# A two-layer trunk: sequence mixing, cross-attention, convolutional feed-forward, with norms

A Trainium2 kernel in Tile, and a series of changes to it. Each change is traced through the code, then its result is given.

The residual stream lies in eight SBUF tiles `xT`, one per 128 features, and each phase (mixing, cross-attention, feed-forward, state-space mixing) reads them through a `Norm` (the first mixing reads the transposed `x` in PSUM instead) and adds its result back. Most weight chunks come in by DMA through the `Stream` object `W`, are split into a high and a low float32r part, and enter PSUM through the three matmuls of `mm3`. `W` is a queue: `cols` appends chunks, and `sproj` and `v_steps` call `W.take()` for the next one, so the order of queueing must equal the order of use. SBUF tiles share slots by tag (`t`, `xq`, `qk`, `wr`), while most phases draw PSUM tiles from one pool of eight `ps` slots. Tile derives the semaphores from the tile accesses, and inside `tc.manual_schedule()` the code's order is kept, so the call lists given to `seq` fix what stands ahead of what.

## The inputs

The reference program's inputs, by name, type and shape:

~~~text
x: float32 [1, 512, 1024]
mem: float32 [1, 256, 1024]
norm_mix: float32 [2, 1024]
norm_xattn: float32 [2, 1024]
norm_ffn: float32 [2, 1024]
norm_mem: float32 [1024]
norm_final: float32 [1024]
ab_w_in: float32 [1, 1024, 2048]
pool_w: float32 [1, 4, 128, 128]
pool_scale: float32 [1, 512]
ab_w_out: float32 [1, 1024, 1024]
ssm_w_in: float32 [1, 1024, 1024]
ssm_lam_re: float32 [1, 64, 64]
ssm_lam_im: float32 [1, 64, 64]
ssm_log_dt: float32 [1, 64]
ssm_b_re: float32 [1, 64, 64, 16]
ssm_b_im: float32 [1, 64, 64, 16]
ssm_c_re: float32 [1, 64, 16, 64]
ssm_c_im: float32 [1, 64, 16, 64]
ssm_d: float32 [1, 1024]
ssm_w_glu: float32 [1, 1024, 2048]
xa_w_q: float32 [2, 1024, 1024]
xa_w_kv: float32 [2, 1024, 2048]
xa_w_o: float32 [2, 1024, 1024]
ffn_w_up: float32 [2, 1024, 5632]
ffn_conv_w: float32 [2, 3, 5632]
ffn_conv_b: float32 [2, 5632]
ffn_w_down: float32 [2, 2816, 1024]
~~~

## The kernel

This version passes the check below. Parts that the changes do not touch are left out, as marked.

~~~python
import math
from contextlib import ExitStack, contextmanager
import concourse.bass as bass
import concourse.tile as tile
from concourse import mybir
from concourse._compat import with_exitstack
F32 = mybir.dt.float32
F32R = mybir.dt.float32r
I32 = mybir.dt.int32
BF16 = mybir.dt.bfloat16
AF = mybir.ActivationFunctionType
ALU = mybir.AluOpType
AX = mybir.AxisListType
S = 512
D = 1024
KD = D // 128
DFF = 2816
NF = DFF // 128
NH = NF // 2
MEM = 256
EPS = 1e-6
WINS = (2, 4, 8, 16)
C_ID = 0
C_EDGE = 128
C_TRI = 192
C_HALF = 320
C_K = 192
C_W = 832
# ... lines 29 to 53 left out
):
    nc = tc.nc
    V, A, G, T = nc.vector, nc.scalar, nc.gpsimd, nc.tensor
    PSUM = bass.MemoryType.PSUM
    cst = ctx.enter_context(tc.tile_pool(name="cst", bufs=1))
    xp = ctx.enter_context(tc.tile_pool(name="xp", bufs=1))
    wp = ctx.enter_context(tc.tile_pool(name="wp", bufs=4))
    tp = ctx.enter_context(tc.tile_pool(name="tp", bufs=32))
    np_ = ctx.enter_context(tc.tile_pool(name="np", bufs=1))
    dr = ctx.enter_context(tc.tile_pool(name="dr", bufs=1, space=bass.MemoryType.DRAM))
    np_.tile([128, 32], F32, tag="pad", name="pad")
    pools = {}
    @contextmanager
    def banks(**n):
        pools.clear()
        with ExitStack() as st:
            for k, v in n.items():
                pools[k] = st.enter_context(tc.tile_pool(name="ps" + k, bufs=v, space=PSUM, reuse_waits="tile"))
            yield
    def psA(name="psA"):
        if "X" in pools:
            return psX(name)
        return pools["A"].tile([128, 512], F32, tag="ps", name=name)
    def psX(name):
        return pools["X"].tile([128, 512], F32, tag="ps", name=name)
    def psB(name="psB"):
        if "X" in pools:
            return psX(name)
        return pools["B"].tile([128, 512], F32, tag="ps", name=name)
    def psC(name="psC"):
        if "X" in pools:
            return psX(name)
        return pools["C"].tile([128, 512], F32, tag="ps", name=name)
    def ttile(name, dt=F32R):
        return tp.tile([128, 512], dt, tag="t", name=name)
    def region(name):
        return tc.tile_pool(name=name, bufs=1, reuse_waits="tile")
    def copy_hi(o, i):
        A.activation(out=o, in_=i, func=AF.Copy)
    def sub_lo(o, i, hi):
        V.tensor_tensor(out=o, in0=i, in1=hi.bitcast(F32), op=ALU.subtract)
    def wchunk(ap):
        p, a, b = ap.shape
        n = a * b
        raw = wp.tile([128, 512], F32, tag="wr", name="wr")
        hi = wp.tile([128, 512], F32R, tag="wh", name="wh")
        lo = wp.tile([128, 512], F32R, tag="wl", name="wl")
# ... lines 101 to 114 left out
    class Stream:
        RAW = 3
# ... lines 117 to 120 left out
        def add(self, ap, kind=0):
            self.todo.append((ap, kind))
        def cols(self, w, m, k0=0, nk=KD, kinds=(0,)):
            i = 0
            while nk:
                n = min(4, nk)
                self.add(w[k0 * 128:(k0 + n) * 128, m * 128:(m + 1) * 128].rearrange("(k p) c -> p k c", p=128),
                         kinds[i % len(kinds)])
                k0 += n
                nk -= n
                i += 1
        def load(self, n=None):
            while self.todo and len(self.raws) < (self.RAW if n is None else n):
                ap, kind = self.todo.pop(0)
                p, a, b = ap.shape
                raw = wp.tile([128, 512], F32, tag="wr", name="wr")
                nc.sync.dma_start(out=raw[:, :a * b].rearrange("p (a b) -> p a b", a=a), in_=ap)
                self.raws.append((raw, a, b, kind))
        def fill(self):
            self.load()
            while self.raws:
                raw, a, b, kind = self.raws[0]
                live = sum(1 for r in self.ready if r[2] == kind) + (self.cur == kind)
                if live >= self.cap[kind]:
                    break
                self.raws.pop(0)
                n = a * b
                hi, lo = (ttile("wth"), ttile("wtl")) if kind else (
                    wp.tile([128, 512], F32R, tag="wh", name="wh"), wp.tile([128, 512], F32R, tag="wl", name="wl"))
                copy_hi(hi[:, :n], raw[:, :n])
                sub_lo(lo[:, :n], raw[:, :n], hi[:, :n])
                self.ready.append((hi[:, :n].rearrange("p (a b) -> p a b", a=a),
                                   lo[:, :n].rearrange("p (a b) -> p a b", a=a), kind))
                self.load()
# ... lines 155 to 160 left out
    W = Stream()
    def sproj(ps, acts, n=512, first=True, last=True):
        k, nk = 0, len(acts)
        while k < nk:
            hi, lo = W.take()
            for q in range(hi.shape[1]):
                mm3(ps, hi[:, q, :], lo[:, q, :], acts[k][0][:, :n], acts[k][1][:, :n],
                    first and k == 0, last and k == nk - 1)
                k += 1
    def mm3(ps, lh, ll, rh, rl, first, last):
        T.matmul(ps, lhsT=lh, rhs=rh, start=first, stop=False)
        T.matmul(ps, lhsT=lh, rhs=rl, start=False, stop=False)
        T.matmul(ps, lhsT=ll, rhs=rh, start=False, stop=last)
    def proj(ps, w, acts, n=512):
        for k in range(len(acts)):
            mm3(ps, w[k][0], w[k][1], acts[k][0][:, :n], acts[k][1][:, :n],
                k == 0, k == len(acts) - 1)
    def tr(o, i, kk=128):
        T.transpose(o, i, ident[:kk, :kk])
    bk = ExitStack()
    bk.enter_context(banks(X=8))
    cs = cst.tile([128, C_K], F32, name="cs")
    ident = cs[:, C_ID:C_ID + 128]
    ones = cst.tile([128, 128], F32, name="ones")
    xT = [xp.tile([128, S], F32, name=f"xT{m}") for m in range(KD)]
    gl = [(norm_mix, 16), (norm_xattn, 16), (norm_ffn, 16), (norm_mem, 8), (norm_final, 8), (pool_scale, 4)]
    goff = [sum(n for _, n in gl[:q]) for q in range(len(gl))]
    NG = sum(n for _, n in gl)
    gcols = cst.tile([128, NG], F32, name="gcols")
    ccols = cst.tile([128, 352], F32, name="ccols")
    def gcol(idx, layer, m):
        c = goff[idx] + layer * KD + m
        return gcols[:, c:c + 1]
# ... lines 194 to 199 left out
    def rsqrt_cols(v, n, name):
        y = np_.tile([128, 4], F32, tag="rc", bufs=3, name=name)
        i = np_.tile([128, 4], I32, tag="rci", bufs=2, name="rci")
        t = np_.tile([128, 4], F32, tag="rct", bufs=2, name="rct")
# ... lines 204 to 211 left out
    def norm_cols(ss, n):
        v = np_.tile([128, 4], F32, tag="rv", bufs=2, name="rv")
        V.tensor_scalar(out=v[:, :n], in0=ss, scalar1=1.0 / D, scalar2=EPS, op0=ALU.mult, op1=ALU.add)
        return rsqrt_cols(v[:, :n], n, "rcol")
    def norm_diag(rc, n, dg=None):
        if dg is None:
            dg = np_.tile([128, 512], F32, tag="sq", bufs=2, name="dg")
# ... lines 219 to 222 left out
    def norm_row(rc, n, perm=False, dst=None, dg=None):
        if dg is None:
            dg = norm_diag(rc, n)
        pr = psC("psrow")
        T.matmul(pr[:, :n * 128], lhsT=ones, rhs=dg[:, :n, :], start=True, stop=True)
        if dst is None:
            dst = np_.tile([128, 512], F32, tag="rbc", bufs=1, name="rbc")
        if perm:
            A.activation(out=dst.rearrange("p (j k) -> p j k", j=8),
                         in_=pr.rearrange("p (k j) -> p j k", j=8), func=AF.Copy)
        else:
            A.activation(out=dst[:, :n * 128], in_=pr[:, :n * 128], func=AF.Copy)
        return dst
    class Norm:
        def __init__(self, idx, layer, perm=False, conv=True, stats=True):
            self.idx, self.layer, self.perm, self.conv, self.stats = idx, layer, perm, conv, stats
            self.acts = []
            if stats:
                self.acc = np_.tile([128, 512], F32, tag="acc", bufs=1, name="acc")
        def tile(self, m, ps=None):
            if self.conv:
                g = gcol(self.idx, self.layer, m)
                h, l = ttile("xh"), ttile("xl")
                if self.perm:
                    src = xT[m].rearrange("p (k j) -> p j k", j=8)
                    ho = h.rearrange("p (j k) -> p j k", j=8)
                    lo = l.rearrange("p (j k) -> p j k", j=8)
                else:
                    src, ho, lo = xT[m] if ps is None else ps, h, l
                A.activation(out=ho, in_=src, func=AF.Copy, scale=g)
                V.scalar_tensor_tensor(out=lo, in0=src, scalar=g, in1=ho.bitcast(F32), op0=ALU.mult, op1=ALU.subtract)
                self.acts.append((h, l))
            if self.stats:
                if m == 0:
                    A.activation(out=self.acc, in_=xT[m], func=AF.Square)
                else:
                    sq = np_.tile([128, 512], F32, tag="sq", bufs=2, name="sq")
                    A.activation(out=sq, in_=xT[m], func=AF.Square)
                    V.tensor_tensor(out=self.acc, in0=self.acc, in1=sq, op=ALU.add)
# ... lines 262 to 270 left out
    def residual(m, ps):
        V.tensor_tensor(out=xT[m], in0=xT[m], in1=ps, op=ALU.add)
    NB = 8
    d_win = [dr.tile([128, 1024], F32, name=f"d_win{b}") for b in range(NB)]
    d_wout = [dr.tile([128, 1024], F32, name=f"d_wout{b}") for b in range(NB)]
    d_t = [dr.tile([128, 1024], F32, name=f"d_t{b}") for b in range(NB)]
    d_tab = [dr.tile([128, 2, 512], F32, name=f"d_tab{b}") for b in range(NB)]
    mu8 = cst.tile([128, 64], F32, name="mu8")
    d_pw = [dr.tile([128, 512], F32, name=f"d_pw{q}") for q in range(4)]
    ph8 = cst.tile([128, 2, 64], F32, name="ph8")
# ... lines 281 to 289 left out
        def tt(o, a, b, op):
            G.tensor_tensor(out=o, in0=a, in1=b, op=op)
# ... lines 292 to 372 left out
        def gtt(o, a, b, op):
            G.tensor_tensor(out=o, in0=a, in1=b, op=op)
# ... lines 375 to 446 left out
    def ssm_tables(rg):
        for b in range(NB):
            tb = [rg.tile([128, 8, 64], F32, tag="tb", bufs=4, name="tb") for _ in range(2)]
            gs = slice(b * 8, b * 8 + 8)
            for q in range(2):
                G.memset(tb[q][:, :, 0:1], 1.0 - q)
                G.tensor_copy(tb[q][:, :, 1], ph8[:, q, gs])
            n = 1
            while n < 63:
                c = min(n, 63 - n)
                tq = rg.tile([128, 8, 32], F32, tag="tq", bufs=2, name="tq")
                bc = [128, 8, c]
                en = [tb[q][:, :, n:n + 1].to_broadcast(bc) for q in range(2)]
                src = [tb[q][:, :, 1:1 + c] for q in range(2)]
                dst = [tb[q][:, :, n + 1:n + 1 + c] for q in range(2)]
                G.tensor_tensor(out=tq[:, :, :c], in0=src[1], in1=en[1], op=ALU.mult)
                G.tensor_tensor(out=dst[0], in0=src[0], in1=en[0], op=ALU.mult)
                G.tensor_tensor(out=dst[0], in0=dst[0], in1=tq[:, :, :c], op=ALU.subtract)
                tq = rg.tile([128, 8, 32], F32, tag="tq", bufs=2, name="tq")
                G.tensor_tensor(out=tq[:, :, :c], in0=src[0], in1=en[1], op=ALU.mult)
                G.tensor_tensor(out=dst[1], in0=src[1], in1=en[0], op=ALU.mult)
                G.tensor_tensor(out=dst[1], in0=dst[1], in1=tq[:, :, :c], op=ALU.add)
                n += c
            for q in range(2):
                nc.gpsimd.dma_start(out=d_tab[b][:, q, :], in_=tb[q].rearrange("p b c -> p (b c)"))
    def ssm_prep(rg):
        now, due = [0], {}
        def at(n, f):
            due.setdefault(now[0] + n, []).append(f)
        for _ in ssm_prep_ops(rg, at):
            for f in due.pop(now[0], []):
                f()
            now[0] += 1
            yield
        while due:
            for f in due.pop(now[0], []):
                f()
            now[0] += 1
            yield
    def ssm_prep_ops(rg, at):
        pB, pBi = (rg.tile([128, 8, 64], F32, tag=f"pw{q}", name="pB") for q in range(2))
        pC, pCi = (rg.tile([128, 9, 64], F32, tag=f"pw{2 + q}", name="pC") for q in range(2))
        def raw_load(src, order, c_major):
            raw = rg.tile([64, 2048], F32, tag="raw", bufs=1, name="raw")
# ... lines 491 to 493 left out
            d = [rg.tile([128, 16, 64], F32, tag=f"rw{q}", bufs=2, name=f"rw{q}") for q in (1, 2)]
            def turn(c0):
                ps = psC("psrw")
                for q in range(8):
                    i_ = rv[:, c0 + q] if c_major else rv[:, :, :, c0 + q]
                    tr(ps[:, q * 64:(q + 1) * 64], i_.rearrange("p a b -> p (a b)"), 64)
                o1, o2 = (t[:, c0:c0 + 8, :].rearrange("p a b -> p (a b)") for t in d)
                at(1, lambda: A.activation(out=o1, in_=ps, func=AF.Copy))
                at(1, lambda: A.activation(out=o2[0:64], in_=ps[64:128], func=AF.Copy))
                at(1, lambda: A.activation(out=o2[64:128], in_=ps[0:64], func=AF.Copy))
            return d, turn
        def hold(name):
            return rg.tile([128, 4, 9, 16], F32, tag="u2", bufs=5, name=name)
# ... lines 507 to 512 left out
        dsk = rg.tile([64, 16], F32, tag="dsk", name="dsk")
        nc.gpsimd.dma_start(out=dsk, in_=ssm_d[0].rearrange("(g c) -> g c", c=16))
        tzs = [rg.tile([128, 4, 128], F32, tag=f"tz{q}", name="tz") for q in range(2)]
# ... lines 516 to 522 left out
        dcol = rg.tile([16, 64], F32, tag="dcol", name="dcol")
# ... lines 524 to 534 left out
        bz = rg.tile([128, 64, 16], F32, tag="bz", name="bz")
        for b in range(2 * NB):
# ... lines 537 to 550 left out
            def turn(big=big, st=st):
                st["ps"] = psC("pswi")
                for q in range(4):
                    tr(st["ps"][:, q * 128:(q + 1) * 128], big[:, q].rearrange("p c j -> p (c j)"))
            def keep(gs=gs, big=big, st=st):
                A.activation(out=bz[:, gs, :], in_=big[:, :, :, 7], func=AF.Copy)
                st["w"] = rg.tile([128, 512], F32, tag="ev", bufs=2, name="wi")
# ... lines 558 to 565 left out
        for b in range(2 * NB):
# ... lines 567 to 581 left out
            def evw(name):
                return rg.tile([128, 4, 16, 8], F32, tag="ev", bufs=2, name=name)
# ... lines 584 to 593 left out
            def keep(st=st):
                st["kt"] = rg.tile([16, 4, 8, 16], F32, tag="kt", bufs=1, name="kt")
                A.activation(out=st["kt"].rearrange("p a b c -> p (a b c)"), in_=st["ps"][0:16, :], func=AF.Copy)
            def spread(b=b, gs=gs, st=st):
                kt = st["kt"]
                dd = rg.tile([16, 4, 16], F32, tag="dd", bufs=2, name="dd")
# ... lines 600 to 613 left out
    class KV:
# ... lines 615 to 623 left out
        def load(self):
            self.mr = []
            for i in range(2):
                r = self.pool.tile([128, 1024], F32, tag=f"vl{i}", name="mrow")
                nc.scalar.dma_start(out=r, in_=mem[0, i * 128:(i + 1) * 128, :])
                self.mr.append(r)
        def square(self, q):
            if q == 0:
                self.ss = np_.tile([128, 4], F32, tag="ssm", bufs=1, name="ssm")
# ... lines 633 to 635 left out
        def stats(self):
# ... lines 637 to 640 left out
            self.dg = norm_diag(rc, 2, ttile("dgm", F32))
        def row(self):
            norm_row(None, 2, dst=rmb, dg=self.dg)
        def acts(self, m0=0, m1=KD):
            if m0 == 0:
                self.ma = []
            for m in range(m0, m1, 2):
                ps = psC("psm")
                for q in range(2):
                    for i in range(2):
                        tr(ps[:, q * MEM + i * 128:q * MEM + (i + 1) * 128],
                           self.mr[i][:, (m + q) * 128:(m + q + 1) * 128])
                for q in range(2):
                    t = ttile("mem")
                    h, l = t[:, 0:MEM], t[:, MEM:2 * MEM]
                    g, p = gcol(3, 0, m + q), ps[:, q * MEM:(q + 1) * MEM]
                    A.activation(out=h, in_=p, func=AF.Copy, scale=g)
                    V.scalar_tensor_tensor(out=l, in0=p, scalar=g, in1=h.bitcast(F32), op0=ALU.mult, op1=ALU.subtract)
                    self.ma.append((h, l))
            if m1 < KD:
                return
            self.kh = self.pool.tile([128, KD, MEM], F32R, tag="kh", name="kh")
            self.kl = self.pool.tile([128, KD, MEM], F32R, tag="kl", name="kl")
        def k(self, m2):
            ps = psB("psk")
            for i in range(2):
                sproj(ps[:, i * MEM:(i + 1) * MEM], self.ma, MEM)
            f = np_.tile([128, 512], F32, tag="ev", bufs=2, name="kf")
            V.tensor_tensor(out=f.rearrange("p (a b) -> p a b", a=2), in0=ps.rearrange("p (a b) -> p a b", a=2),
                            in1=rmb.unsqueeze(1).to_broadcast([128, 2, MEM]), op=ALU.mult)
            hv = self.kh[:, 2 * m2:2 * m2 + 2, :].rearrange("p a b -> p (a b)")
            lv = self.kl[:, 2 * m2:2 * m2 + 2, :].rearrange("p a b -> p (a b)")
            copy_hi(hv, f)
            sub_lo(lv, f, hv)
        def v_steps(self, half, n=8):
            cs_ = slice(half * 512, half * 512 + 512)
            st = {}
            def step(k0):
# ... lines 679 to 681 left out
                for k in range(k0, k0 + n):
                    wh, wl = W.take()
                    mh, ml = self.ma[k]
                    for i in range(2):
                        sl = slice(i * 128, (i + 1) * 128)
                        mm3(pv[i], mh[:, sl], ml[:, sl], wh[:, 0, :], wl[:, 0, :], k == 0, k == KD - 1)
                if k0 + n == KD:
                    if half == 0:
                        self.vh = [self.pool.tile([128, D], F32R, tag=f"vh{i}", name="vh") for i in range(2)]
                        self.vl = [self.pool.tile([128, D], F32R, tag=f"vl{i}", name="vl") for i in range(2)]
                    for i in range(2):
                        A.activation(out=self.vh[i][:, cs_], in_=pv[i], func=AF.Copy, scale=rm[:, i:i + 1])
                        V.scalar_tensor_tensor(out=self.vl[i][:, cs_], in0=pv[i], scalar=rm[:, i:i + 1],
                                               in1=self.vh[i][:, cs_].bitcast(F32), op0=ALU.mult, op1=ALU.subtract)
# ... lines 696 to 699 left out
        def all(self):
            return self.kh, self.kl, self.vh, self.vl
    NG1 = 3
    def glu_col(i):
        return (i + 1) % 2 * KD + i // 2
# ... lines 705 to 724 left out
    def xattn_weights(layer):
        for m in range(KD):
            W.cols(xa_w_q[layer], m)
        for k0 in (0, 4):
            for m in range(3):
                W.cols(xa_w_o[layer], m, k0, 4)
        for m in range(3, KD):
            W.cols(xa_w_o[layer], m)
    mix = [None] * KD
    rm = cst.tile([128, 4], F32, name="rm")
    rmb = cst.tile([128, MEM], F32, name="rmb")
    kv0 = tc.alloc_tile_pool(name="kv0", bufs=1, reuse_waits="tile")
    halves = kv0.tile([128, 512], BF16, tag="halves", name="halves")
# ... lines 738 to 751 left out
    for q in ("kh", "kl"):
        t = kv0.tile([128, 2048], F32, tag=q, name="par")
        par += [t[:, c * 512:(c + 1) * 512] for c in range(4)]
    for q in ("vh0", "vh1"):
        t = kv0.tile([128, 1024], F32, tag=q, name="par")
        par += [t[:, c * 512:(c + 1) * 512] for c in range(2)]
    def wide(name):
        return ttile(name, F32) if name in ("sprd", "spo") else par.pop(0)
    params = ssm_params(wide)
    kvm = KV(kv0)
    turning = [None, False]
    def step(n=1):
# ... lines 764 to 766 left out
    def turn_on():
        turning[1] = True
    n_mix0 = Norm(0, 0, stats=False)
    ss0 = np_.tile([128, 4], F32, tag="rv", bufs=2, name="ss0")
    pv = []
    with tc.tile_pool(name="rg0", bufs=1, reuse_waits="tile") as rg, tc.manual_schedule():
        rows = rg.tile([128, 512], F32, tag="rows", name="rows")
        def gain_rows(q, eng):
            ap, n = gl[q]
            flat = ap if len(ap.shape) == 1 else ap.rearrange("a b -> (a b)")
            eng.dma_start(out=rows[goff[q]:goff[q] + n, 0:128], in_=flat.rearrange("(r c) -> r c", c=128))
        xb = []
        def x_block():
            c = len(xb)
            t = rg.tile([128, 4, 256], F32, tag="xb", bufs=4, name="xb")
            src = x[0, :, c * 256:(c + 1) * 256].rearrange("(i p) d -> p i d", p=128)
            if c == 0:
                nc.sync.dma_start(out=t[:, :, 0:128], in_=src[:, :, 0:128])
                W.load(1)
                nc.sync.dma_start(out=t[:, :, 128:256], in_=src[:, :, 128:256])
            else:
                nc.sync.dma_start(out=t, in_=src)
            xb.append(t)
        nc.sync.dma_start(out=cs, in_=consts[:, 0:C_K])
        gain_rows(0, nc.scalar)
        A.preload_act_table_set("natural_log_exp_and_others")
        G.memset(ones, 1.0)
        step(6)
        for c in range(4):
            x_block()
            W.load(c if c > 1 else 1)
        cm = rg.tile([128, C_W - C_K], F32, tag="cm", name="cm")
        nc.sync.dma_start(out=cm, in_=consts[:, C_K:C_W])
        for q in range(1, len(gl)):
            gain_rows(q, nc.sync)
        cwf = ffn_conv_w.rearrange("l i (r c) -> (l i r) c", c=128)
        cbf = ffn_conv_b.rearrange("l (r c) -> (l r) c", c=128)
        nc.sync.dma_start(out=rows[:, 128:256], in_=cwf[0:128, :])
        nc.sync.dma_start(out=rows[:, 256:384], in_=cwf[128:256, :])
        nc.sync.dma_start(out=rows[0:8, 384:512], in_=cwf[256:264, :])
        nc.sync.dma_start(out=rows[8:96, 384:512], in_=cbf)
        ssb = np_.tile([128, 4, 4], F32, tag="ssb", name="ssb")
        xps = {}
        def x_tile(m):
            c, o = m // 2, (m % 2) * 128
            if m == 0:
                pc = psC("pscol")
                tr(pc[:, 0:16], rows[0:16, 0:128], 16)
                V.tensor_copy(gcols[:, 0:16], pc[:, 0:16])
            ps = psC("psx")
            for i in range(4):
                tr(ps[:, i * 128:(i + 1) * 128], xb[c][:, i, o:o + 128])
            xps[m] = ps
            n_mix0.tile(m, ps)
        def x_keep(m):
            if m % 2:
                A.activation(out=xT[m], in_=xps[m], func=AF.Copy)
            else:
                V.tensor_copy(xT[m], xps[m])
        def x_squares(c):
            junk = ttile("junk", F32)
            for i in range(4):
                A.activation(out=junk[:, 0:256], in_=xb[c][:, i, :], func=AF.Square, accum_out=ssb[:, i, c:c + 1])
        vw = {}
        def v_step(k, rows_=range(4)):
            if k == 0 and not pv:
                pv.extend(psC(f"psv{i}") for i in range(4))
            if k not in vw:
                vw[k] = W.take()
            wh, wl = vw[k]
            xh, xl = n_mix0.acts[k]
            for i in rows_:
                sl = slice(i * 128, (i + 1) * 128)
                mm3(pv[i], xh[:, sl], xl[:, sl], wh[:, 0, :], wl[:, 0, :], k == 0, k == KD - 1)
        mats = ttile("mats")
        tri, negr = (mats[:, q * 128:(q + 1) * 128] for q in range(2))
        def columns():
            ps = psC("pscol2")
            tr(ps[:, 0:NG], rows[:NG, 0:128], NG)
            tr(ps[:, 128:256], rows[:, 128:256])
            tr(ps[:, 256:384], rows[:, 256:384])
            tr(ps[:, 384:480], rows[:96, 384:512], 96)
            V.tensor_copy(gcols[:, 16:NG], ps[:, 16:NG])
            V.tensor_copy(ccols, ps[:, 128:480])
            V.tensor_copy(tri, cm[:, C_TRI - C_K:C_TRI - C_K + 128])
            V.tensor_scalar(out=negr, in0=ones, scalar1=-1.0, scalar2=None, op0=ALU.mult)
            V.tensor_copy(halves, cm[:, C_HALF - C_K:C_HALF - C_K + 512])
        warm = psC("warm")
        def busy(n):
            for _ in range(n):
                T.matmul(warm[:, 0:128], lhsT=ones, rhs=ones, start=True, stop=True)
        busy(7)
        W.cap[0] = 1
# ... lines 860 to 867 left out
        for m in range(2, KD):
# ... lines 869 to 871 left out
            x_keep(m - 2)
# ... lines 873 to 879 left out
        v_step(7)
        kvm.load()
        columns()
    with region("rgA1") as rg, tc.manual_schedule():
        def rt(tag, bufs, name, dt=F32):
            return rg.tile([128, 512], dt, tag=tag, bufs=bufs, name=name)
        vh, vl = [], []
        for i in range(4):
            h = rt("v", 8, "vh", F32R)
            l = rt("v", 8, "vl", F32R)
            A.activation(out=h, in_=pv[i], func=AF.Copy, scale=rcol0[:, i:i + 1])
            V.scalar_tensor_tensor(out=l, in0=pv[i], scalar=rcol0[:, i:i + 1], in1=h.bitcast(F32),
                                   op0=ALU.mult, op1=ALU.subtract)
            vh.append(h)
            vl.append(l)
        qk, rbc0 = {}, []
        def qk_tile(name, scale):
            ps = psB("psqk")
            sproj(ps, n_mix0.acts)
            if not rbc0:
                rbc0.append(norm_row(None, 4, dg=dg0))
            f = np_.tile([128, 512], F32, tag="ev", bufs=2, name="qkf")
            V.scalar_tensor_tensor(out=f, in0=ps, scalar=scale, in1=rbc0[0], op0=ALU.mult, op1=ALU.mult)
            if name[1] == 3:
                t = kv0.tile([128, 1024], F32R, tag="vh0" if name[0] == "q" else "vh1", name="qk3")
# ... lines 905 to 910 left out
        def bt(tag, n2, n1, b, name, dt=F32):
            w, n = (512, n2) if b < 2 else (256, n1)
            return rg.tile([128, w], dt, tag=tag + ("", "", "h")[b], bufs=n, name=name)
        BANKS = ([(0, 0)], [(1, 0), (3, 384)], [(2, 0)])
        BW = (512, 512, 256)
        PLACE = {0: (0, 0), 1: (1, 0), 2: (2, 0), 3: (1, 384)}
        hst = {}
        def sb_z(h):
# ... lines 919 to 942 left out
            for b in (1, 2, 0):
# ... lines 944 to 948 left out
                ll = np_.tile([128, 512], F32R, tag="sq" if b < 2 else "acc", bufs=2 if b < 2 else 1, name="spl")
# ... lines 950 to 998 left out
        def pool_sum(g):
# ... lines 1000 to 1007 left out
            pw = np_.tile([128, 128], F32, tag="pw", bufs=1, name="pw")
            nc.scalar.dma_start(out=pw, in_=pool_w[0, g])
            pool_p[g] = (u, cur, pw)
        def pool_fin(g):
            u, cur, pw = pool_p[g]
            w = WINS[g]
            p = np_.tile([128, 512], F32, tag="ev", bufs=2, name="pf")
# ... lines 1015 to 1028 left out
        def ab_out(m):
            order = (4, 5, 6, 7, 0, 1, 2, 3)
            ps = psB("psab")
            sproj(ps, [mix[c] for c in order])
            return ps
        step()
        def seq(*fs):
            for f in fs:
                if type(f) is int:
                    step(f)
                else:
                    f()
        fin = lambda: step(30)
        vv = {}
        def va(q):
            if not vv:
                vv[0], vv[1] = kvm.v_steps(0, 4), kvm.v_steps(1, 4)
            vv[q // 2][q % 2]()
        v_ = lambda q: (lambda: va(q))
        q_ = lambda p: (lambda: qk_tile(("q", p), 0.125))
        sq = lambda q: (lambda: kvm.square(q))
        k_ = lambda p: (lambda: qk_tile(("k", p), 1.0))
        z_ = lambda h: (lambda: sb_z(h))
        f_ = lambda h: (lambda: sb_f(h))
        p_ = lambda h: (lambda: sb_p(h))
        u_ = lambda g: (lambda: pool_in(g))
        ud = lambda g: (lambda: pool_sum(g))
        uf = lambda g: (lambda: pool_fin(g))
        um = lambda g: (lambda: pool_mm(g))
        kk = lambda m: (lambda: kvm.k(m))
        acts = lambda q: (lambda: kvm.acts(2 * q, 2 * q + 2))
        seq(1, q_(0), sq(0), sq(1), k_(0), 1, u_(3), 1, z_(0), ud(3), sq(2), q_(1), u_(2), uf(3), sq(3), 1)
        seq(f_(0), z_(1), k_(1), p_(0), 1, 1)
        seq(f_(1), ud(2), z_(2), um(3), q_(2), uf(2), 1, p_(1), u_(1), um(2))
        seq(f_(2), kvm.stats, ud(1), z_(3), 1, u_(0), 1, uf(1), kvm.row, k_(2), 1, 1, 1, turn_on, p_(2))
        seq(f_(3), 1, um(1), 1, ud(0), 1, 1, q_(3), 1, z_(4), 1, 1, acts(0), acts(1), k_(3), 1, acts(2), p_(3), acts(3), fin)
        seq(f_(4), uf(0), z_(5), kk(0), p_(4), um(0), kk(1))
        seq(f_(5), z_(6), kk(2), p_(5), kk(3), v_(0))
        seq(f_(6), z_(7), v_(1), p_(6))
        seq(f_(7), v_(2), v_(3), p_(7))
        for m in range(KD):
            ps = ab_out(m)
            residual(m, ps)
            n_xa0.tile(m)
    bk.close()
    def xattn(rg, layer, norm, kv, nxt):
# ... lines 1075 to 1077 left out
        def q_tile():
            ps = psA("psq")
            sproj(ps, norm.acts)
            if st["rc"] is None:
                st["rc"] = norm.stats_cols()
            elif len(ps_) == 2:
                st["rbc"] = norm_row(st["rc"], 4)
            ps_[len(ps_)] = ps
        def q_out():
            i = len(st["q"])
            f = np_.tile([128, 512], F32, tag="ev", bufs=2, name="qf")
            V.scalar_tensor_tensor(out=f, in0=ps_[i], scalar=1.0 / 16.0, in1=st["rbc"], op0=ALU.mult, op1=ALU.mult)
            a = rg.tile([128, 512], F32R, tag="xq", bufs=8, name="xqh")
            b = rg.tile([128, 512], F32R, tag="xq", bufs=8, name="xql")
            copy_hi(a, f)
            sub_lo(b, f, a)
            st["q"].append((a, b))
        def q_full():
            q_tile()
            q_out()
        def scores(h):
            for half in range(2):
                ps = psA("pssc")
                for i in range(2):
                    tk = slice((2 * half + i) * 128, (2 * half + i + 1) * 128)
                    for d in range(2):
                        qh, ql = st["q"][2 * h + d]
                        mm3(ps[:, i * MEM:(i + 1) * MEM], qh[:, tk], ql[:, tk],
                            kh[:, 2 * h + d, :], kl[:, 2 * h + d, :], d == 0, d == 1)
                mx = rg.tile([128, 2], F32, tag="mx", bufs=4, name="mx")
                sm = rg.tile([128, 2], F32, tag="sm", bufs=4, name="sm")
                V.tensor_reduce(out=mx, in_=ps.rearrange("p (a b) -> p a b", a=2), op=ALU.max, axis=AX.X, negate=True)
                p = rg.tile([128, 2, MEM], F32, tag="p", bufs=4, name="p")
                for i in range(2):
                    A.activation(out=p[:, i, :], in_=ps[:, i * MEM:(i + 1) * MEM], func=AF.Exp,
                                 bias=mx[:, i:i + 1], accum_out=sm[:, i:i + 1])
                pts[h, half] = (p, sm)
            for half in range(2):
                p, sm = pts[h, half]
                V.reciprocal(out=sm, in_=sm)
                for i in range(2):
                    V.tensor_scalar(out=p[:, i, :], in0=p[:, i, :], scalar1=sm[:, i:i + 1], scalar2=None, op0=ALU.mult)
        def turn(h):
            pt[h] = []
            for mt in range(2):
                ps = psA("pspt")
                for half in range(2):
                    p, _ = pts[h, half]
                    for i in range(2):
                        tk = slice((2 * half + i) * 128, (2 * half + i + 1) * 128)
                        tr(ps[:, tk], p[:, i, mt * 128:(mt + 1) * 128])
                a = rg.tile([128, 512], F32R, tag="pt", bufs=4, name="pth")
                b = rg.tile([128, 512], F32R, tag="pt", bufs=4, name="ptl")
                copy_hi(a, ps)
                sub_lo(b, ps, a)
                pt[h].append((a, b))
        def values(h):
            for d in range(2):
                ps = psA("pspv")
                cc = slice((2 * h + d) * 128, (2 * h + d + 1) * 128)
                for mt in range(2):
                    mm3(ps, vh[mt][:, cc], vl[mt][:, cc], pt[h][mt][0], pt[h][mt][1], mt == 0, mt == 1)
                a, b = ttile("oh"), ttile("ol")
                copy_hi(a, ps)
                sub_lo(b, ps, a)
                st["o"].append((a, b))
        NP = 3
        op = {}
        def o_first(m):
            op[m] = psA("pso")
            sproj(op[m], st["o"][0:4], last=False)
        q_tile()
        q_tile()
        q_tile()
        q_out()
        q_out()
        q_out()
        q_full()
        scores(0)
        q_full()
        turn(0)
        scores(1)
        values(0)
        q_full()
        turn(1)
        q_full()
        values(1)
        scores(2)
        q_full()
        turn(2)
        scores(3)
        values(2)
        o_first(0)
        turn(3)
        o_first(1)
        values(3)
        o_first(2)
        for m in range(KD):
            if m < NP:
                sproj(op[m], st["o"][4:8], first=False)
                ps = op[m]
# ... lines 1179 to 1182 left out
            nxt.tile(m)
    def ffn(rg, layer, norm, hid_extra, tail):
        acts = norm.acts
        rbc = None
        todo, cur = [], [None]
# ... lines 1188 to 1194 left out
        def up_conv(t):
            nonlocal rbc
            ps = psB("psup")
            proj(ps, cur[0], acts)
            fetch()
            if rbc is None:
                _, rbc = norm.finish()
            u = rg.tile([128, 512], F32, tag="fu", bufs=2, name="fu")
            V.tensor_tensor(out=u, in0=ps, in1=rbc, op=ALU.mult)
            c = rg.tile([128, 512], F32, tag="fc", bufs=3, name="fc")
            A.activation(out=c, in_=u, func=AF.Identity, scale=cwcol(layer, 2, t), bias=cbcol(layer, t))
            V.scalar_tensor_tensor(out=c[:, 1:], in0=u[:, :511], scalar=cwcol(layer, 1, t), in1=c[:, 1:],
                                   op0=ALU.mult, op1=ALU.add)
# ... lines 1208 to 1211 left out
        for hf in range(2):
            hid = []
            for j in range(hf * NH, (hf + 1) * NH):
# ... lines 1215 to 1219 left out
                for nm in ("hh", "hl"):
                    if cnt % 12 < hid_extra:
                        hl.append(rg.tile([128, 512], F32R, tag="hx", bufs=2 * hid_extra, name=nm))
# ... lines 1223 to 1229 left out
            for m in range(KD):
# ... lines 1231 to 1233 left out
                if hf == 1 and m < 2 * tail:
                    k0 = (NF - tail + m // 2) * 128
                    raw = wp.tile([128, 512], F32, tag="wr", name="wr")
# ... lines 1237 to 1243 left out
    def ffn_side(rg, layer, norm, hid_extra, nxt, side):
        acts = norm.acts
        SIDE = ((2, 2, 1), (1, 1, 1))
        st = {"n": 0}
        wait = {}
        def conv(t, ps):
            u = rg.tile([128, 512], F32, tag="fu", bufs=2, name="fu")
            V.tensor_tensor(out=u, in0=ps, in1=st["rbc"], op=ALU.mult)
            c = rg.tile([128, 512], F32, tag="fc", bufs=3, name="fc")
# ... lines 1253 to 1276 left out
        for hf in range(2):
            hid = []
            for j in range(hf * NH, (hf + 1) * NH):
# ... lines 1280 to 1287 left out
                for nm in ("hh", "hl"):
                    if st["n"] % 12 < hid_extra:
                        hl.append(rg.tile([128, 512], F32R, tag="hx", bufs=2 * hid_extra, name=nm))
# ... lines 1291 to 1295 left out
            for m in range(KD):
# ... lines 1297 to 1312 left out
                if hf == 1:
                    nxt.tile(m)
    def finish(hid, late):
        n = len(hid)
        acc = np_.tile([128, 512], F32, tag="acc", bufs=1, name="acc")
        po, sqs, xg = {}, {}, {}
        def mm(th, m):
# ... lines 1320 to 1329 left out
            else:
                sq = np_.tile([128, 512], F32, tag="sq", bufs=2, name="sq")
# ... lines 1332 to 1338 left out
        def turn(th, m):
            if m == 0:
                po[th] = [[psB("psout") for _ in range(2)] for _ in range(2)]
            for i in range(2):
                tr(po[th][i][m // 4][:, (m % 4) * 128:(m % 4) * 128 + 128],
                   xg[th, m][:, i * 128:(i + 1) * 128])
        def scales(th):
# ... lines 1346 to 1352 left out
            v = np_.tile([128, 4], F32, tag="rv", bufs=2, name="rv")
            t = np_.tile([128, 4], F32, tag="rct", bufs=2, name="rct")
            y = np_.tile([128, 4], F32, tag="rc", bufs=3, name="rc")
# ... lines 1356 to 1375 left out
        with tc.manual_schedule():
            for m in range(KD):
                mm(0, m)
                if m == 1:
                    A.preload_act_table_set("natural_log_exp_and_others")
                    A.activation(out=np_.tile([128, 4], F32, tag="rci", bufs=2, name="lg"), in_=ones[:, 0:4], func=AF.Ln)
# ... lines 1382 to 1400 left out
    d_u = [dr.tile([8, 16, 8, 64], F32, name=f"d_u{b}") for b in range(NB)]
    d_y = [dr.tile([8, 16, 8, 64], F32, name=f"d_y{b}") for b in range(NB)]
    def ssm(rg, norm, nxt, kvm):
        def rt(tag, bufs, name, dt=F32):
            return rg.tile([128, 512], dt, tag=tag, bufs=bufs, name=name)
        hbs = [rg.tile([128, 8, 65], F32, tag=f"hb{i}", name="hb") for i in range(2)]
        mub = rg.tile([128, 8, 64], F32, tag="mub", name="mub")
# ... lines 1408 to 1412 left out
        def wtile(tag, kvtag, b, name):
            if b == 2:
                t = kvm.pool.tile([128, 1024], F32, tag=kvtag, name=name)
            else:
                t = rg.tile([128, 1024], F32, tag=tag, bufs=2, name=name)
# ... lines 1418 to 1485 left out
        def p4(b):
            yf = hs[b]
            yh, yl = ttile("yh"), ttile("yl")
            copy_hi(yh, yf)
            sub_lo(yl, yf, yh)
            y_acts.append((yh, yl))
        with tc.manual_schedule():
            vv = kvm.v_steps(0, 2) + kvm.v_steps(1, 2)
            rows = {}
            def st():
                rows["rc"] = norm.stats_cols()
            def row():
                rows["rbc"] = norm_row(rows["rc"], 4, True)
            ac = lambda q: (lambda: kvm.acts(2 * q, 2 * q + 2))
            lx = lambda b: (lambda: load_x(b))
            ly = lambda b: (lambda: load_y(b))
            um = lambda b: (lambda: u_mm(b))
            uo = lambda b: (lambda: u_out(b))
            sg = lambda b: (lambda: sg_load(b))
            x1 = lambda b: (lambda: p1(b))
            x2 = lambda b: (lambda: p2(b))
            x3 = lambda b: (lambda: p3(b))
            yl = lambda b: (lambda: y_load(b))
            x4 = lambda b: (lambda: p4(b))
            kk = lambda q: (lambda: kvm.k(q))
            vs_ = lambda q: vv[q]
            def seq(*fs):
                for f in fs:
                    f()
            seq(lx(0), kvm.load, um(0), st, um(1), row, uo(0), sg(0), uo(1), sg(1), lx(1), ly(0), um(2), ac(0), uo(2), sg(2), um(3), ac(1), ac(2), ac(3), lx(2), ly(1))
            seq(x1(0), x2(0), uo(3), lx(3), ly(2))
            seq(x1(1), um(4), uo(4), x2(1), x3(0), lx(4), ly(3), sg(3), yl(0), kk(0))
            seq(x1(2), um(5), uo(5), x2(2), x3(1), ly(4), sg(4), kk(1), yl(1))
            seq(x1(3), um(6), uo(6), x2(3), x3(2), lx(5), yl(2), sg(5), kk(2))
            seq(x1(4), um(7), uo(7), x2(4), x3(3), lx(6), sg(6), x4(0), yl(3))
            seq(x1(5), ly(5), kk(3), vs_(0), x2(5), x3(4), ly(6), lx(7), sg(7), yl(4), x4(1), vs_(1))
            seq(x1(6), vs_(2), x2(6), x3(5), ly(7), yl(5), x4(2), x4(3), vs_(3))
            seq(x1(7), vs_(4), x2(7), x3(6), yl(6), vs_(5), x4(4), vs_(6), x3(7), yl(7), x4(5), vs_(7), x4(6))
            gps = []
            for i in range(NG1):
# ... lines 1526 to 1529 left out
            if dbg is not None and "y" in dbg:
                for m in range(KD):
                    nc.sync.dma_start(out=dbg["y"][m], in_=d_y[m].rearrange("g c j k -> (g c) (j k)"))
            for i in range(2 * KD):
                if i < NG1:
# ... lines 1535 to 1540 left out
                if i % 2 == 0:
                    sg = ttile("sig", F32)
                    A.activation(out=sg, in_=ps, func=AF.Sigmoid)
                else:
                    V.tensor_tensor(out=sg, in0=sg, in1=ps, op=ALU.mult)
                    xv = xT[m].rearrange("p (k j) -> p j k", j=8)
                    V.tensor_tensor(out=xv, in0=xv, in1=sg.rearrange("p (j k) -> p j k", j=8), op=ALU.add)
                    nxt.tile(m)
    def dump(name):
        if dbg is not None and name in dbg:
            for m in range(KD):
                nc.sync.dma_start(out=dbg[name][m], in_=xT[m])
    bk = ExitStack()
    bk.enter_context(banks(X=8))
    dump("x_mix0")
    n_f0 = Norm(2, 0)
    with region("rgA2") as rg, tc.manual_schedule():
        ssm_tables(rg)
        xattn(rg, 0, n_xa0, kvm.all(), n_f0)
    kv0.release()
    bk.close()
    dump("x_xa0")
    n_mix1 = Norm(0, 1, perm=True)
    with banks(X=8), region("rgB") as rg, tc.manual_schedule():
# ... lines 1565 to 1571 left out
    kv1 = tc.alloc_tile_pool(name="kv1", bufs=1, reuse_waits="tile")
    with banks(X=8), region("rgC") as rg:
# ... lines 1574 to 1578 left out
    with banks(X=8), region("rgD") as rg, tc.manual_schedule():
        xattn(rg, 1, n_xa1, kvm1.all(), n_f1)
    kv1.release()
    dump("x_xa1")
    bk = ExitStack()
    bk.enter_context(banks(A=3, B=4, C=1))
    with region("rgE") as rg:
        ffn(rg, 1, n_f1, 12, 3)
    bk.close()
_INS = ['x', 'mem', 'norm_mix', 'norm_xattn', 'norm_ffn', 'norm_mem', 'norm_final',
        'ab_w_in', 'pool_w', 'pool_scale', 'ab_w_out',
        'ssm_w_in', 'ssm_lam_re', 'ssm_lam_im', 'ssm_log_dt', 'ssm_b_re', 'ssm_b_im',
        'ssm_c_re', 'ssm_c_im', 'ssm_d', 'ssm_w_glu',
        'xa_w_q', 'xa_w_kv', 'xa_w_o',
        'ffn_w_up', 'ffn_conv_w', 'ffn_conv_b', 'ffn_w_down']
def kernel(**inputs):
    import numpy as np
    import concourse.bacc as bacc
    from concourse.bass_utils import run_bass_kernel_spmd
    nc = bacc.Bacc("TRN2", target_bir_lowering=False, num_devices=1)
    arrays, args = {}, []
    for name in _INS:
        a = np.ascontiguousarray(inputs[name])
        arrays[f"in_{name}_dram"] = a
        args.append(nc.dram_tensor(f"in_{name}_dram", a.shape, mybir.dt.from_np(a.dtype), kind="ExternalInput").ap())
    c = _consts()
    arrays["in_consts_dram"] = c
    args.append(nc.dram_tensor("in_consts_dram", c.shape, F32, kind="ExternalInput").ap())
    o = nc.dram_tensor("out_0_dram", (S, D), F32, kind="ExternalOutput").ap()
    with tile.TileContext(nc) as tc:
        trunk_kernel(tc, *args, o)
    r = run_bass_kernel_spmd(nc, [arrays], core_ids=[0])
    return r.results[0]["out_0_dram"].reshape(1, S, D)
~~~

## The check

Each version is built for the chip and then run in the instruction-level simulator with its race detector on. The run must end, and the outputs must be finite and agree with the reference within bounds. A version can fail by a data race (a PSUM bank conflict among them), a semaphore race, a deadlock, NaN or inf, wrong values, a read of memory that it has not written, or a refusal by the build. The simulator fills memory that was never written with NaN and refuses most reads of bytes that still belong to an earlier tile. Tile gives a tile its slot at its first write; tiles of one tag take their slots in the order in which the code first writes them, while other ready work may be reordered; a deadlock over slots is found when the kernel is built.

## Change 1, to the kernel above

~~~diff
--- before.py
+++ after.py
@@ -726,9 +726,9 @@
         for m in range(KD):
             W.cols(xa_w_q[layer], m)
         for k0 in (0, 4):
-            for m in range(3):
+            for m in range(4):
                 W.cols(xa_w_o[layer], m, k0, 4)
-        for m in range(3, KD):
+        for m in range(4, KD):
             W.cols(xa_w_o[layer], m)
     mix = [None] * KD
     rm = cst.tile([128, 4], F32, name="rm")
@@ -1061,8 +1061,8 @@
         seq(f_(0), z_(1), k_(1), p_(0), 1, 1)
         seq(f_(1), ud(2), z_(2), um(3), q_(2), uf(2), 1, p_(1), u_(1), um(2))
         seq(f_(2), kvm.stats, ud(1), z_(3), 1, u_(0), 1, uf(1), kvm.row, k_(2), 1, 1, 1, turn_on, p_(2))
-        seq(f_(3), 1, um(1), 1, ud(0), 1, 1, q_(3), 1, z_(4), 1, 1, acts(0), acts(1), k_(3), 1, acts(2), p_(3), acts(3), fin)
-        seq(f_(4), uf(0), z_(5), kk(0), p_(4), um(0), kk(1))
+        seq(f_(3), 1, um(1), 1, ud(0), 1, 1, q_(3), 1, z_(4), 1, 1, acts(0), acts(1), k_(3), 1, acts(2), p_(3), acts(3))
+        seq(f_(4), fin, uf(0), z_(5), kk(0), p_(4), um(0), kk(1))
         seq(f_(5), z_(6), kk(2), p_(5), kk(3), v_(0))
         seq(f_(6), z_(7), v_(1), p_(6))
         seq(f_(7), v_(2), v_(3), p_(7))
@@ -1070,7 +1070,6 @@
             ps = ab_out(m)
             residual(m, ps)
             n_xa0.tile(m)
-    bk.close()
     def xattn(rg, layer, norm, kv, nxt):
         kh, kl, vh, vl = kv
         st = {"q": [], "o": [], "rc": None, "rbc": None}
@@ -1141,7 +1140,7 @@
                 copy_hi(a, ps)
                 sub_lo(b, ps, a)
                 st["o"].append((a, b))
-        NP = 3
+        NP = 4
         op = {}
         def o_first(m):
             op[m] = psA("pso")
@@ -1165,13 +1164,14 @@
         scores(2)
         q_full()
         turn(2)
+        o_first(0)
         scores(3)
         values(2)
-        o_first(0)
+        o_first(1)
         turn(3)
-        o_first(1)
+        o_first(2)
         values(3)
-        o_first(2)
+        o_first(3)
         for m in range(KD):
             if m < NP:
                 sproj(op[m], st["o"][4:8], first=False)
@@ -1550,18 +1550,15 @@
         if dbg is not None and name in dbg:
             for m in range(KD):
                 nc.sync.dma_start(out=dbg[name][m], in_=xT[m])
-    bk = ExitStack()
-    bk.enter_context(banks(X=8))
     dump("x_mix0")
     n_f0 = Norm(2, 0)
     with region("rgA2") as rg, tc.manual_schedule():
         ssm_tables(rg)
         xattn(rg, 0, n_xa0, kvm.all(), n_f0)
     kv0.release()
-    bk.close()
     dump("x_xa0")
     n_mix1 = Norm(0, 1, perm=True)
-    with banks(X=8), region("rgB") as rg, tc.manual_schedule():
+    with region("rgB") as rg, tc.manual_schedule():
         side = ssm_prep(rg)
         next(side)
         ffn_side(rg, 0, n_f0, 4, n_mix1, side)
@@ -1570,15 +1567,16 @@
     dump("x_f0")
     n_xa1 = Norm(1, 1)
     kv1 = tc.alloc_tile_pool(name="kv1", bufs=1, reuse_waits="tile")
-    with banks(X=8), region("rgC") as rg:
+    with region("rgC") as rg:
         kvm1 = KV(kv1)
         W.cap[1] = 2
         ssm(rg, n_mix1, n_xa1, kvm1)
     dump("x_mix1")
     n_f1 = Norm(2, 1)
-    with banks(X=8), region("rgD") as rg, tc.manual_schedule():
+    with region("rgD") as rg, tc.manual_schedule():
         xattn(rg, 1, n_xa1, kvm1.all(), n_f1)
     kv1.release()
+    bk.close()
     dump("x_xa1")
     bk = ExitStack()
     bk.enter_context(banks(A=3, B=4, C=1))
~~~

The change raises `NP` and the half-column queue to four, moves the `o_first` calls, places `fin` after `f_(4)`, and keeps one `banks(X=8)` open through `rgD`. Two things are to be checked: whether eight `ps` slots suffice while four `op` tiles stay open, and whether `fin` ends every use of the `par` tiles before `kk(0)` first writes `kh` and `kl`.

`psA`, `psB` and `psC` all draw from `pools["X"]`, eight slots. `o_first(0)` stands behind `values(1)`, so `st["o"][0:4]` is complete, and behind the fifth `q_full`, which makes the eighth `q_tile` call, so `W` holds `xa_w_o` next: four first halves for the `o_first` calls, then four second halves for `m < NP`, as `range(4)` queues them. One `op` tile is open during `scores(3)` and `values(2)`, two during `turn(3)`, three during `values(3)`, four after that. Each of those calls opens two `ps` tiles and issues their readers itself, so the peak is five of eight. The one pool stays open until `bk.close()`, ahead of `banks(A=3, B=4, C=1)`.

`wide` hands out `par` views of the `kh`, `kl`, `vh0` and `vh1` tiles, and `fin` is `step(30)`. It moves across `f_(4)` alone; `z_(5)` and `kk(0)` stay behind it, and the number of steps ahead of `kk(0)` is unchanged. `self.kh` and `self.kl` are first written by `copy_hi` and `sub_lo` in `kk(0)`, behind `fin`, so the accesses to the `par` tiles that their slot waits look at all stand ahead of them.

Verdict: it passes the check.

Result: the version passed the check.

## Change 2, on top of change 1

This one passes the check and is taken as given; a later change starts from it.

~~~diff
--- before.py
+++ after.py
@@ -796,15 +796,16 @@
             x_block()
             W.load(c if c > 1 else 1)
         cm = rg.tile([128, C_W - C_K], F32, tag="cm", name="cm")
-        nc.sync.dma_start(out=cm, in_=consts[:, C_K:C_W])
-        for q in range(1, len(gl)):
-            gain_rows(q, nc.sync)
-        cwf = ffn_conv_w.rearrange("l i (r c) -> (l i r) c", c=128)
-        cbf = ffn_conv_b.rearrange("l (r c) -> (l r) c", c=128)
-        nc.sync.dma_start(out=rows[:, 128:256], in_=cwf[0:128, :])
-        nc.sync.dma_start(out=rows[:, 256:384], in_=cwf[128:256, :])
-        nc.sync.dma_start(out=rows[0:8, 384:512], in_=cwf[256:264, :])
-        nc.sync.dma_start(out=rows[8:96, 384:512], in_=cbf)
+        def row_loads():
+            nc.sync.dma_start(out=cm, in_=consts[:, C_K:C_W])
+            for q in range(1, len(gl)):
+                gain_rows(q, nc.sync)
+            cwf = ffn_conv_w.rearrange("l i (r c) -> (l i r) c", c=128)
+            cbf = ffn_conv_b.rearrange("l (r c) -> (l r) c", c=128)
+            nc.sync.dma_start(out=rows[:, 128:256], in_=cwf[0:128, :])
+            nc.sync.dma_start(out=rows[:, 256:384], in_=cwf[128:256, :])
+            nc.sync.dma_start(out=rows[0:8, 384:512], in_=cwf[256:264, :])
+            nc.sync.dma_start(out=rows[8:96, 384:512], in_=cbf)
         ssb = np_.tile([128, 4, 4], F32, tag="ssb", name="ssb")
         xps = {}
         def x_tile(m):
@@ -869,6 +870,8 @@
             x_tile(m)
             W.cap[0] = min(4, m + 1)
             W.fill()
+            if m == 5:
+                row_loads()
             x_keep(m - 2)
             v_step(m - 1)
             x_squares(m - 4) if m >= 4 else None
@@ -900,8 +903,8 @@
                 rbc0.append(norm_row(None, 4, dg=dg0))
             f = np_.tile([128, 512], F32, tag="ev", bufs=2, name="qkf")
             V.scalar_tensor_tensor(out=f, in0=ps, scalar=scale, in1=rbc0[0], op0=ALU.mult, op1=ALU.mult)
-            if name[1] == 3:
-                t = kv0.tile([128, 1024], F32R, tag="vh0" if name[0] == "q" else "vh1", name="qk3")
+            if name == ("q", 3):
+                t = kv0.tile([128, 1024], F32R, tag="vh0", name="qk3")
                 h, l = t[:, 0:512], t[:, 512:1024]
             else:
                 h, l = rt("qk", 6, "qkh", F32R), rt("qk", 6, "qkl", F32R)
@@ -1061,7 +1064,7 @@
         seq(f_(0), z_(1), k_(1), p_(0), 1, 1)
         seq(f_(1), ud(2), z_(2), um(3), q_(2), uf(2), 1, p_(1), u_(1), um(2))
         seq(f_(2), kvm.stats, ud(1), z_(3), 1, u_(0), 1, uf(1), kvm.row, k_(2), 1, 1, 1, turn_on, p_(2))
-        seq(f_(3), 1, um(1), 1, ud(0), 1, 1, q_(3), 1, z_(4), 1, 1, acts(0), acts(1), k_(3), 1, acts(2), p_(3), acts(3))
+        seq(f_(3), 1, um(1), 1, ud(0), 1, 1, q_(3), 1, z_(4), 1, 1, acts(0), acts(1), k_(3), 1, acts(2), acts(3), p_(3))
         seq(f_(4), fin, uf(0), z_(5), kk(0), p_(4), um(0), kk(1))
         seq(f_(5), z_(6), kk(2), p_(5), kk(3), v_(0))
         seq(f_(6), z_(7), v_(1), p_(6))
@@ -1150,14 +1153,14 @@
         q_tile()
         q_out()
         q_out()
-        q_out()
         q_full()
         scores(0)
+        q_out()
         q_full()
         turn(0)
         scores(1)
+        q_full()
         values(0)
-        q_full()
         turn(1)
         q_full()
         values(1)
@@ -1512,13 +1515,14 @@
             def seq(*fs):
                 for f in fs:
                     f()
-            seq(lx(0), kvm.load, um(0), st, um(1), row, uo(0), sg(0), uo(1), sg(1), lx(1), ly(0), um(2), ac(0), uo(2), sg(2), um(3), ac(1), ac(2), ac(3), lx(2), ly(1))
-            seq(x1(0), x2(0), uo(3), lx(3), ly(2))
+            seq(lx(0), kvm.load, um(0), st, um(1), row, uo(0), sg(0), uo(1), sg(1), lx(1), ly(0), um(2), ac(0), uo(2), sg(2), um(3), lx(2), ly(1))
+            A.activation(out=np_.tile([128, 4], F32, tag="rci", bufs=2, name="gl"), in_=ones[:, 0:4], func=AF.Gelu_apprx_tanh)
+            seq(x1(0), ac(1), ac(2), x2(0), uo(3), ac(3), lx(3), ly(2))
             seq(x1(1), um(4), uo(4), x2(1), x3(0), lx(4), ly(3), sg(3), yl(0), kk(0))
             seq(x1(2), um(5), uo(5), x2(2), x3(1), ly(4), sg(4), kk(1), yl(1))
             seq(x1(3), um(6), uo(6), x2(3), x3(2), lx(5), yl(2), sg(5), kk(2))
             seq(x1(4), um(7), uo(7), x2(4), x3(3), lx(6), sg(6), x4(0), yl(3))
-            seq(x1(5), ly(5), kk(3), vs_(0), x2(5), x3(4), ly(6), lx(7), sg(7), yl(4), x4(1), vs_(1))
+            seq(kk(3), x1(5), ly(5), vs_(0), x2(5), x3(4), ly(6), lx(7), sg(7), yl(4), x4(1), vs_(1))
             seq(x1(6), vs_(2), x2(6), x3(5), ly(7), yl(5), x4(2), x4(3), vs_(3))
             seq(x1(7), vs_(4), x2(7), x3(6), yl(6), vs_(5), x4(4), vs_(6), x3(7), yl(7), x4(5), vs_(7), x4(6))
             gps = []
~~~

## Change 3, on top of change 2

~~~diff
--- before.py
+++ after.py
@@ -653,10 +653,12 @@
                 for q in range(2):
                     t = ttile("mem")
                     h, l = t[:, 0:MEM], t[:, MEM:2 * MEM]
-                    g, p = gcol(3, 0, m + q), ps[:, q * MEM:(q + 1) * MEM]
-                    A.activation(out=h, in_=p, func=AF.Copy, scale=g)
-                    V.scalar_tensor_tensor(out=l, in0=p, scalar=g, in1=h.bitcast(F32), op0=ALU.mult, op1=ALU.subtract)
+                    A.activation(out=h, in_=ps[:, q * MEM:(q + 1) * MEM], func=AF.Copy, scale=gcol(3, 0, m + q))
                     self.ma.append((h, l))
+                for q in range(2):
+                    h, l = self.ma[m + q]
+                    V.scalar_tensor_tensor(out=l, in0=ps[:, q * MEM:(q + 1) * MEM], scalar=gcol(3, 0, m + q),
+                                           in1=h.bitcast(F32), op0=ALU.mult, op1=ALU.subtract)
             if m1 < KD:
                 return
             self.kh = self.pool.tile([128, KD, MEM], F32R, tag="kh", name="kh")
@@ -1515,14 +1517,13 @@
             def seq(*fs):
                 for f in fs:
                     f()
-            seq(lx(0), kvm.load, um(0), st, um(1), row, uo(0), sg(0), uo(1), sg(1), lx(1), ly(0), um(2), ac(0), uo(2), sg(2), um(3), lx(2), ly(1))
-            A.activation(out=np_.tile([128, 4], F32, tag="rci", bufs=2, name="gl"), in_=ones[:, 0:4], func=AF.Gelu_apprx_tanh)
-            seq(x1(0), ac(1), ac(2), x2(0), uo(3), ac(3), lx(3), ly(2))
+            seq(lx(0), kvm.load, um(0), st, um(1), row, uo(0), sg(0), uo(1), sg(1), lx(1), ly(0), um(2), ac(0), uo(2), sg(2), um(3), ac(1), ac(2), ac(3), lx(2), ly(1))
+            seq(x1(0), x2(0), uo(3), lx(3), ly(2))
             seq(x1(1), um(4), uo(4), x2(1), x3(0), lx(4), ly(3), sg(3), yl(0), kk(0))
             seq(x1(2), um(5), uo(5), x2(2), x3(1), ly(4), sg(4), kk(1), yl(1))
             seq(x1(3), um(6), uo(6), x2(3), x3(2), lx(5), yl(2), sg(5), kk(2))
             seq(x1(4), um(7), uo(7), x2(4), x3(3), lx(6), sg(6), x4(0), yl(3))
-            seq(kk(3), x1(5), ly(5), vs_(0), x2(5), x3(4), ly(6), lx(7), sg(7), yl(4), x4(1), vs_(1))
+            seq(x1(5), ly(5), kk(3), vs_(0), x2(5), x3(4), ly(6), lx(7), sg(7), yl(4), x4(1), vs_(1))
             seq(x1(6), vs_(2), x2(6), x3(5), ly(7), yl(5), x4(2), x4(3), vs_(3))
             seq(x1(7), vs_(4), x2(7), x3(6), yl(6), vs_(5), x4(4), vs_(6), x3(7), yl(7), x4(5), vs_(7), x4(6))
             gps = []
~~~

In `KV.acts` the change writes both `h` halves before both `l` halves, and in `ssm` it restores `ac(1)` to `ac(3)` before `lx(2)`, `kk(3)` after `ly(5)`, without the Gelu activation. Two things are to be checked: whether `self.ma[m + q]` is the pair for column `m + q`, and whether `acts` finds free `ps` slots between `um(3)` and `uo(3)`.

`acts` sets `self.ma = []` when `m0 == 0` and appends two pairs for each `m`, which steps by 2. Both users call it in order, `acts(0)` to `acts(3)` in one and `ac(0)` to `ac(3)` in the other, so the list has exactly `m` entries when the loop reaches `m`. The first `q` loop appends entries `m` and `m + 1`, and the second reads `self.ma[m + q]` for the same `q`, the same half of `ps` and the same `gcol(3, 0, m + q)`. The pair is the right one. `l` reads `h`, which the first loop has already written through ACT, and Tile orders that read behind the write.

Each `ac` opens one `psm` tile, since two halves of `MEM` = 256 columns fill its 512, and its four readers stand in the same call. Three calls thus ask for three slots even if none were reused. `um(0)`, the `psst` tile of `st`, `um(1)` and the `psrow` tile of `row` share the eight slots ahead of `uo(0)`, with at most three of them open at once. With `um(3)` alone open, seven remain. `kk(3)` still stands between `um(7)` and `vs_(0)`.

Verdict: it passes the check.

Result: the version passed the check.

## Change 4, to the kernel above

~~~diff
--- before.py
+++ after.py
@@ -1151,14 +1151,14 @@
         q_tile()
         q_out()
         q_out()
-        q_out()
         q_full()
         scores(0)
+        q_out()
         q_full()
         turn(0)
         scores(1)
+        q_full()
         values(0)
-        q_full()
         turn(1)
         q_full()
         values(1)
@@ -1558,10 +1558,9 @@
         ssm_tables(rg)
         xattn(rg, 0, n_xa0, kvm.all(), n_f0)
     kv0.release()
-    bk.close()
     dump("x_xa0")
     n_mix1 = Norm(0, 1, perm=True)
-    with banks(X=8), region("rgB") as rg, tc.manual_schedule():
+    with region("rgB") as rg, tc.manual_schedule():
         side = ssm_prep(rg)
         next(side)
         ffn_side(rg, 0, n_f0, 4, n_mix1, side)
@@ -1570,15 +1569,16 @@
     dump("x_f0")
     n_xa1 = Norm(1, 1)
     kv1 = tc.alloc_tile_pool(name="kv1", bufs=1, reuse_waits="tile")
-    with banks(X=8), region("rgC") as rg:
+    with region("rgC") as rg:
         kvm1 = KV(kv1)
         W.cap[1] = 2
         ssm(rg, n_mix1, n_xa1, kvm1)
     dump("x_mix1")
     n_f1 = Norm(2, 1)
-    with banks(X=8), region("rgD") as rg, tc.manual_schedule():
+    with region("rgD") as rg, tc.manual_schedule():
         xattn(rg, 1, n_xa1, kvm1.all(), n_f1)
     kv1.release()
+    bk.close()
     dump("x_xa1")
     bk = ExitStack()
     bk.enter_context(banks(A=3, B=4, C=1))
~~~

The change moves one `q_out` behind `scores(0)` and one `q_full` ahead of `values(0)` in `xattn`, and keeps one `banks(X=8)` open from `rgA2` through `rgD`. Two things are to be checked: whether `q_out` reads from `ps_` the tile belonging to its `st["q"]` index, and whether each phase's `ps` tiles are released for the next phase in the shared pool.

`q_out` reads `ps_[i]` with `i = len(st["q"])`, and `q_tile` stores at `len(ps_)`. Three `q_tile` calls fill `ps_[0]` to `ps_[2]`, the third also setting `st["rbc"]`. Two `q_out` calls make entries 0 and 1; `q_full` stores `ps_[3]` and turns `ps_[2]` into entry 2. `scores(0)` needs 0 and 1. The moved `q_out` turns `ps_[3]` into entry 3, and from there each `q_full` uses the tile it stored. `scores(1)` finds 2 and 3, `scores(2)` finds 4 and 5, `scores(3)` finds 6 and 7. Each index meets its own tile. An entry takes two of the eight `xq` slots; entry 4 is the first to reuse any, and it stands behind `scores(0)`, which reads entries 0 and 1. `values(0)` takes nothing from `W` and still precedes `turn(1)`, which reuses the four `pt` slots.

`pools["X"]` now lives from `rgA2` through `rgD`, with eight slots of one 2 KiB bank. The tiles in `ps_` and `op` are made and read inside `xattn`, and a slot is free after its tile's last access, so no later phase depends on an older tile. `bk.close()` comes ahead of `banks(A=3, B=4, C=1)`; the Trainium skill's page "PSUM — Partial Sum Buffer" gives eight banks, which that call needs whole.

Verdict: it passes the check.

Result: the version passed the check.

## Change 5, on top of change 1

~~~diff
--- before.py
+++ after.py
@@ -726,9 +726,9 @@
         for m in range(KD):
             W.cols(xa_w_q[layer], m)
         for k0 in (0, 4):
-            for m in range(4):
+            for m in range(3):
                 W.cols(xa_w_o[layer], m, k0, 4)
-        for m in range(4, KD):
+        for m in range(3, KD):
             W.cols(xa_w_o[layer], m)
     mix = [None] * KD
     rm = cst.tile([128, 4], F32, name="rm")
@@ -1150,14 +1150,14 @@
         q_tile()
         q_out()
         q_out()
-        q_out()
         q_full()
         scores(0)
+        q_out()
         q_full()
         turn(0)
         scores(1)
+        q_full()
         values(0)
-        q_full()
         turn(1)
         q_full()
         values(1)
@@ -1512,13 +1512,14 @@
             def seq(*fs):
                 for f in fs:
                     f()
-            seq(lx(0), kvm.load, um(0), st, um(1), row, uo(0), sg(0), uo(1), sg(1), lx(1), ly(0), um(2), ac(0), uo(2), sg(2), um(3), ac(1), ac(2), ac(3), lx(2), ly(1))
-            seq(x1(0), x2(0), uo(3), lx(3), ly(2))
+            seq(lx(0), kvm.load, um(0), st, um(1), row, uo(0), sg(0), uo(1), sg(1), lx(1), ly(0), um(2), ac(0), uo(2), sg(2), um(3), lx(2), ly(1))
+            A.activation(out=np_.tile([128, 4], F32, tag="rci", bufs=2, name="gl"), in_=ones[:, 0:4], func=AF.Gelu_apprx_tanh)
+            seq(x1(0), ac(1), ac(2), x2(0), uo(3), ac(3), lx(3), ly(2))
             seq(x1(1), um(4), uo(4), x2(1), x3(0), lx(4), ly(3), sg(3), yl(0), kk(0))
             seq(x1(2), um(5), uo(5), x2(2), x3(1), ly(4), sg(4), kk(1), yl(1))
             seq(x1(3), um(6), uo(6), x2(3), x3(2), lx(5), yl(2), sg(5), kk(2))
             seq(x1(4), um(7), uo(7), x2(4), x3(3), lx(6), sg(6), x4(0), yl(3))
-            seq(x1(5), ly(5), kk(3), vs_(0), x2(5), x3(4), ly(6), lx(7), sg(7), yl(4), x4(1), vs_(1))
+            seq(kk(3), x1(5), ly(5), vs_(0), x2(5), x3(4), ly(6), lx(7), sg(7), yl(4), x4(1), vs_(1))
             seq(x1(6), vs_(2), x2(6), x3(5), ly(7), yl(5), x4(2), x4(3), vs_(3))
             seq(x1(7), vs_(4), x2(7), x3(6), yl(6), vs_(5), x4(4), vs_(6), x3(7), yl(7), x4(5), vs_(7), x4(6))
             gps = []
~~~

The change returns the half-column `xa_w_o` queue to three columns while `NP` stays four, reorders `q_out` and `q_full` in `xattn`, and reorders `ac` and `kk(3)` in `ssm` with a Gelu activation. Two things are to be checked: whether the `mr` tiles stay intact until the later `ac` calls, and whether `o_first` and the closing loop take `xa_w_o` chunks in queued order.

The `mr` tiles hold `vl0` and `vl1`, one slot each, until the `tr` calls of `acts` have read them. `self.vl` first takes those tags at `vs_(3)`, in the list opened by `x1(6)`; `ac(3)` stands in the list opened by `x1(0)`. Against that claim the tiles stay intact (`wtile` also draws on this pool at `b == 2`, under a `kvtag` given in the lines left out), and `acts` takes no chunk from `W`.

With `range(3)` the `xa_w_o` queue, as (column, first k tile), is (0,0), (1,0), (2,0), (0,4), (1,4), (2,4), (3,0), (3,4), then column 4. `xattn` keeps `NP = 4` and calls `o_first(0)` to `o_first(3)`, each one `W.take()` for `st["o"][0:4]`. The fourth call wants (3,0) and receives (0,4). The closing loop then gives `m = 0` the chunk (1,4), `m = 1` the chunk (2,4), `m = 2` the chunk (3,0) and `m = 3` the chunk (3,4).

Those eight takes use exactly the first eight chunks, all 128 × 4 × 128, so nothing stalls and no shape is refused. Columns 0 to 3 each take one wrong chunk in both layers, and the residual carries them to the output as wrong values.

Verdict: it gives wrong values.

Result: the version gave wrong values.

~~~text
output 0 (1, 512, 1024): relative error 7.074e-01 (under 2e-2 is asked for); farthest at (0, 510, 352): 4.603410243988037 for -5.615907669067383
~~~
